# A change to a kernel

A Trainium2 kernel in raw Bass. Each change is traced through the code before it is run; then its result is given, and at the end why.

## The inputs

From the reference program:

~~~python
D_MODEL = 1024
BATCH = 1
SEQ = 256
DEPTH = 2
POOL_WINDOWS = (2, 4, 8, 16)
POOL_WIDTH = 512
POOL_GROUP = POOL_WIDTH // len(POOL_WINDOWS)
N_HEADS = 8
HEAD_DIM = 64
ATTN_WIDTH = N_HEADS * HEAD_DIM
MOBA_BLOCK = 256
MOBA_TOP_K = 3
Q_CHUNK = 64
ROPE_THETA = 10000.0
N_BRANCH = 2
IN_WIDTH = POOL_WIDTH + 3 * ATTN_WIDTH + N_BRANCH * D_MODEL
D_FF = 2816
EPS = 1e-6
NEG = -1e30
GDN_HEADS = 4
GDN_DK = 128
GDN_DV = 128
GDN_CONV = 4
GDN_CHUNK = 64
RET_HEADS = 4
RET_DK = 64
RET_DV = 128
RET_CHUNK = 64
DIL_HEADS = 4
DIL_DH = 128
DIL_PATTERNS = ((128, 1), (512, 4), (2048, 16))
DIFF_HEADS = 4
DIFF_DK = 64
DIFF_DV = 128
Q_BLOCK = 128
GDN_QK_W = GDN_HEADS * GDN_DK
GDN_V_W = GDN_HEADS * GDN_DV
GDN_CONV_W = 2 * GDN_QK_W + GDN_V_W
RET_QK_W = RET_HEADS * RET_DK
RET_V_W = RET_HEADS * RET_DV
IN0_SPLITS = (GDN_CONV_W, GDN_V_W, GDN_HEADS, GDN_HEADS, RET_QK_W, RET_QK_W, RET_V_W, RET_V_W)
IN0_W = sum(IN0_SPLITS)
MIX0_W = GDN_V_W + RET_V_W
def setup_inputs(seed=0):
    out = dict(first_inputs(seed))
    for name, value in second_inputs(seed + 1).items():
        if name != "x":
            out[name + "_2"] = value
    return out
def setup_inputs(seed=0):
    import zlib
    import numpy as np
    out = dict(_drawn_inputs(seed))
    spreads = {}
    factors = {'q_norm': 3.072,
     'k_norm': 2.902,
     'l0_ffn1_norm_2': 6.898,
     'l0_mix_norm_2': 3.474,
     'l0_gdn_norm_2': 8.0,
     'l0_ffn2_norm_2': 8.0,
     'l1_ffn1_norm_2': 8.0,
     'l1_mix_norm_2': 15.443,
     'l1_lambda_q1_2': 3.592,
     'l1_lambda_k1_2': 7.087,
     'l1_lambda_k2_2': 8.0,
     'l1_diff_norm_2': 200.0,
     'l1_ffn2_norm_2': 31.612,
     'final_norm_2': 24.286}
    for name, (base, spread) in spreads.items():
        noise = np.random.default_rng([zlib.crc32(name.encode()), seed]).standard_normal(out[name].shape)
        drawn = base * np.exp(spread * noise) if base else spread * noise
        out[name] = jnp.asarray(drawn.astype(out[name].dtype))
    for name, factor in factors.items():
        out[name] = (out[name] * factor).astype(out[name].dtype)
    return out
~~~

## The kernel

This version passes the check below. Parts that the changes do not touch are left out, as marked.

~~~python
from contextlib import ExitStack
import math
import concourse.bass as bass
from concourse import mybir
F32 = mybir.dt.float32
F32R = mybir.dt.float32r
ALU = mybir.AluOpType
ACT = mybir.ActivationFunctionType
AX_X = mybir.AxisListType.X
P = 128
SEQ = 256
TT = SEQ // P
D = 1024
KT = D // P
# ... lines 15 to 20 left out
EPS = 1e-6
NEG = -1e30
PIECE = 2048
SLOTS = 3
def starts(program, per_phase):
    out = [0]
    for kind in program:
        out.append(out[-1] + per_phase[kind])
# ... lines 29 to 35 stand in the diff
TURNS = {"ffn": 1, "pool_attn": 2, "delta_ret": 1, "dil_diff": 1}
PRODUCTS = {"ffn": 1, "pool_attn": 3, "delta_ret": 1, "dil_diff": 1}
CHUNKS = {"ffn": 0, "pool_attn": 8, "delta_ret": 4, "dil_diff": 6}
ACT_EVACS = {"ffn": 0, "pool_attn": 8, "delta_ret": 8, "dil_diff": 12}
MAPS = {"ffn": 0, "pool_attn": 8, "delta_ret": 0, "dil_diff": 12}
ROUNDS = {"ffn": 0, "pool_attn": 2, "delta_ret": 0, "dil_diff": 6}
HEAD_NORMS = {"ffn": 0, "pool_attn": 2, "delta_ret": 4, "dil_diff": 4}
# ... lines 43 to 45 left out
def build(nc, program, t):
# ... lines 47 to 51 left out
    evac0 = starts(program, ACT_EVACS)
    map0 = starts(program, MAPS)
    round0 = starts(program, ROUNDS)
    head_norm0 = starts(program, HEAD_NORMS)
# ... lines 56 to 59 left out
    with ExitStack() as ctx:
        def sb(name, shape, dt=F32):
            return ctx.enter_context(nc.sbuf_tensor(name, shape, dt))
        def sem(name):
            return ctx.enter_context(nc.semaphore(name))
        bank = [ctx.enter_context(nc.psum_tensor(f"bank{i}", [P, 512], F32)) for i in range(8)]
        w_raw = [sb(f"w_raw{s}", [P, PIECE]) for s in range(SLOTS)]
# ... lines 67 to 71 left out
        ident = sb("ident", [P, P])
        minus_half = sb("minus_half", [P, 16])
        stat = sb("stat", [P, 3, TT])
        xt_hi = sb("xt_hi", [P, KT, SEQ], F32R)
        xt_lo = sb("xt_lo", [P, KT, SEQ], F32R)
# ... lines 77 to 82 left out
        mix = sb("mix", [P, MIX_FLOATS])
        expsum = sb("expsum", [P, 2, TT, 8])
        negmax = sb("negmax", [P, 2, TT])
        hstat = sb("hstat", [P, 3, 16])
        def carve(sizes):
            parts, at = {}, 0
            for name, size in sizes.items():
                parts[name] = mix[:, at:at + size]
                at += size
            assert at <= MIX_FLOATS, at
            return parts
        landed = [sem(f"weights_landed{s}") for s in range(SLOTS)]
# ... lines 95 to 103 stand in the diff
        gain_in = sem("gain_in")
        x_ready = sem("x_ready")
# ... lines 106 to 117 left out
        dve_step = sem("dve_step")
# ... lines 119 to 121 left out
        act_evac = sem("chunk_tile_taken_by_act")
        gate_added = sem("gate_bias_added")
        hsq_done = sem("head_squares_done")
        hmean_ready = sem("head_mean_ready")
        hrstd_ready = sem("head_rstd_ready")
        diff_done = sem("pool_difference_done")
        diff_ready = sem("pool_difference_ready")
# ... lines 129 to 131 left out
        qk_ready = sem("qk_roped")
# ... lines 133 to 141 left out
        o_ready = sem("attention_round_ready")
        ot_done = sem("attention_transposed")
# ... lines 144 to 150 stand in the diff
            "xt0_ready", "x0_turned", "x0_ready", "level_masked", "t1_done", "t1_ready", "y_done", "x_updated",
            "vb_ready", "kbe_ready", "kd_ready", "u_done", "u_ready", "wt_done", "wt_ready", "rqk_turned", "rqk_ready",
            "rs_done", "rs_ready", "ro_done", "ro_ready", "oa_ready", "sq_ready", "half_normed", "vw_done", "vn_ready",
            "ds_done", "s_ready", "o_done", "gz_ready")}
        ba_hi = sb("ba_hi", [P, KT * 8], F32R)
        ba_lo = sb("ba_lo", [P, KT * 8], F32R)
# ... lines 157 to 162 left out
        half_ready = sem("minus_half_ready")
# ... lines 164 to 185 left out
        def psum3(b, k):
            return bank[b][:, :].rearrange("p (k q) -> p k q", k=k)
# ... lines 188 to 194 stand in the diff
        G = carve(dict(ct_co=4120, k_kd=1024, q_qd_u=1024, v_vb=1024, kb_kbe=1024, gz=1024, rqk_ob=1024, rv=1024,
                       rg=1024, decay_oa=1024, kt_rt=1024, qt_pr=1024, kbt_wt=1024, qdt=1024,
                       ones=128, before=128, after=128, sub=256, below=128, level=768, ret=1024, rope=256,
                       gdn_norm=128, conv=48, alog_dt=8, ba=64, ab=64, gates=64, e4=32, gc=8))
        G_PARAMS = ("ones", "before", "after", "sub", "below", "level", "ret", "rope", "gdn_norm", "conv", "alog_dt", "ba")
# ... lines 200 to 208 left out
        tok = lambda v, d=512: v.rearrange("p (t d) -> p t d", t=TT)
        heads = lambda v, w=64: v.rearrange("p (t h d) -> p t h d", t=TT, d=w)
        def causal_map(g, q_t, k_t, off, width):
            return [(q_t[off:off + width, 0:P], k_t[off:off + width, 0:P]),
# ... lines 213 to 223 stand in the diff
            with sp.Fori(1, rounds) as i:
                for s in range(SLOTS):
                    sp.wait_ge(lo_done, i * SLOTS + (s + 1 - SLOTS))
                    sp.dma_start(w_raw[s][:, :], t["weights"][i * SLOTS + s]).then_inc(landed[s], 16)
            for m in range(rounds * SLOTS, n_pieces):
                s = m % SLOTS
                sp.wait_ge(lo_done, m + 1 - SLOTS)
                sp.dma_start(w_raw[s][:, :], t["weights"][m]).then_inc(landed[s], 16)
            for tt in range(TT):
                sp.wait_ge(xn_ready, TT * normed0[-1] + tt + 1)
                sp.dma_start(t["out"][tt * P:(tt + 1) * P, :], xn[:, tt, :]).then_inc(stored, 16)
            sp.wait_ge(stored, 16 * TT)
        @block.gpsimd
        def _(pool):
            def rstd(k, tt):
                pool.wait_ge(mean_ready, TT * k + tt + 1)
                nc.gpsimd.tensor_tensor(stat[:, 2, tt:tt + 1], stat[:, 1, tt:tt + 1], minus_half[:, 0:1], ALU.pow).then_inc(rstd_ready, 1)
            pool.dma_start(ident[:, :], t["ident"]).then_inc(id_in, 16)
            pool.dma_start(gain[:, :], t["gains"]).then_inc(gain_in, 16)
            pool.memset(minus_half[:, :], -0.5).then_inc(half_ready, 1)
            pool.wait_ge(half_ready, 1)
            def head_rstd(i, n, at=0):
                pool.wait_ge(hmean_ready, i + 1)
                nc.gpsimd.tensor_tensor(hstat[:, 2, at:at + n], hstat[:, 1, at:at + n], minus_half[:, 0:n], ALU.pow).then_inc(hrstd_ready, 1)
            def load_pool_attn(i):
                for name in A_PARAMS:
                    src = t["a_" + name][i] if name in ("pool_w", "pool_scale", "qk_norm") else t["a_" + name]
# ... lines 251 to 256 stand in the diff
                    pool.dma_start(B[name], src.to_broadcast([P, src.shape[1]]) if src.shape[0] == 1 else src).then_inc(params_in, 16)
            def load_delta_ret():
                for name in G_PARAMS:
                    src = t["g_" + name]
                    pool.dma_start(G[name], src.to_broadcast([P, src.shape[1]]) if src.shape[0] == 1 else src).then_inc(params_in, 16)
                for _ in range(2):
# ... lines 263 to 270 stand in the diff
                    else:
                        pool.wait_ge(M["t1_done"], TT * (l - 1))
                    m = G["level"][:, l * P:(l + 1) * P].unsqueeze(1).broadcast_to([P, 8, P])
# ... lines 274 to 289 left out
            for k in range(norms):
# ... lines 291 to 297 left out
                if program[k] == "ffn":
                    load_params(k + 1)
                if program[k] == "pool_attn":
# ... lines 301 to 306 stand in the diff
                    delta_ret(k)
        @block.scalar
        def _(act):
            def split_hi(m, s, skip=False):
                if m == 0:
                    for q in range(4):
                        part = slice(q * 512, (q + 1) * 512)
                        act.wait_ge(first_landed[q], 16)
                        nc.scalar.activation(w_hi[0][:, part], w_raw[0][:, part], ACT.Copy).then_inc(
# ... lines 316 to 320 left out
                nc.scalar.activation(w_hi[s][:, :], w_raw[s][:, :], ACT.Copy).then_inc(hi_done, 1)
            def landed_count(m, s):
# ... lines 323 to 329 stand in the diff
                for j in halves:
                    tt, g = j // 2, j % 2
                    act.wait_ge(xt_done, 4 * turn + j + 1)
                    toks = slice(tt * P, (tt + 1) * P)
                    if norm is None:
                        nc.scalar.activation(xt_hi[:, 4 * g:4 * g + 4, toks], psum3(4 + j, 4), ACT.Copy).then_inc(xt_hi_done, 1)
# ... lines 336 to 341 left out
            def ffn(f, k):
                base = first_piece[k]
                def gates(c):
# ... lines 345 to 418 left out
            def pool_attn(k, i):
                n0, e0, g0 = first_piece[k], evac0[k], map0[k]
# ... lines 421 to 467 left out
            def delta_ret(k):
                n0, e0 = first_piece[k], evac0[k]
                gates, e4 = G["gates"], G["e4"]
# ... lines 471 to 482 left out
                def silu_conv(i):
                    act.wait_ge(M["conv_ready"], i + 1)
                    nc.scalar.activation(co[i % 2], co[i % 2], ACT.Silu).then_inc(M["co_ready"], 1)
                def take_tokens(i, dst):
                    act.wait_ge(M["co_turned"], i + 1)
                    copy_banks(4, dst, "tm_ready")
# ... lines 489 to 498 left out
                for p in range(PIECES["delta_ret"]):
                    ahead(n0 + p)
                    if p == 0:
# ... lines 502 to 504 left out
                        nc.scalar.activation(gates[:, 48:56], gates[:, 40:48], ACT.Exp, scale=-1.0).then_inc(M["exps_ready"], 1)
                        act.wait_ge(M["exps_ready"], 1)
                        nc.scalar.activation(gates[:, 24:32], gates[:, 24:32], ACT.Ln, bias=1.0).then_inc(M["softplus_ready"], 1)
                    if p == 1:
                        act.wait_ge(M["gcum_copied"], 1)
                        nc.scalar.activation(e4, bank[5][:, 0:32], ACT.Exp).then_inc(M["e4_ready"], 1)
                        take_channels(0)
                    if p == 2:
                        act.wait_ge(M["diff_ready"], 1)
                        nc.scalar.activation(G["decay_oa"], G["decay_oa"], ACT.Exp).then_inc(M["decay_ready"], 1)
                    if p == 3:
                        silu_conv(0)
                        take_channels(1)
                        take_tokens(0, G["k_kd"])
                        square(0, G["k_kd"], ("tm_ready", 1))
                    if p == 5:
# ... lines 521 to 537 stand in the diff
                        copy_banks(6, G["qdt"], "qdt_ready")
                    if p == 9:
# ... lines 540 to 572 left out
            def dil_diff(k):
                n0, e0, g0, c0 = first_piece[k], evac0[k], map0[k], turned0[k]
# ... lines 575 to 624 left out
            def turned_qk(c, name, b0, bufs=A):
                act.wait_ge(qkt_done, c + 1)
                for b in range(2):
                    ins = nc.scalar.activation(bufs[name][:, b * 512:(b + 1) * 512], bank[b0 + b][:, :], ACT.Copy)
                ins.then_inc(qkt_ready, 1)
            seen = {"pool_attn": 0}
# ... lines 631 to 636 stand in the diff
                    xt_high(0, 0, (2, 3))
                    split_hi(1, 1, True)
# ... lines 639 to 657 left out
        def _(dve):
# ... lines 659 to 701 left out
            def ffn(f, k):
# ... lines 703 to 760 left out
            def delta_ret(k):
                n0, e0, h0 = first_piece[k], evac0[k], head_norm0[k]
                gates = G["gates"]
                per_head = lambda v: v.rearrange("p (n w) -> p n w", w=P)
                th = lambda v: v.unsqueeze(2).broadcast_to([P, 8, P])
                beta, e4, gc = gates[:, 56:64], G["e4"], G["gc"]
                eg, edec = e4[:, 0:8], e4[:, 8:16]
                conv = G["conv"]
                tab = G["rope"].rearrange("p (c t d) -> p c t d", c=2, t=TT)
                ret = G["ret"].rearrange("p (h q) -> p h q", h=4)
                def convolve(i):
                    dve.wait_ge(M["ct_ready"], i + 1)
                    for j in range(3):
                        for c in range(4):
                            w = (4 * i + c) * 4 + j
                            ins = nc.vector.scalar_tensor_tensor(out=co[i % 2][:, c, :], in0=ct[i % 2][:, c, j:j + SEQ],
                                                                 scalar=conv[:, w:w + 1], in1=co[i % 2][:, c, :],
                                                                 op0=ALU.mult, op1=ALU.add)
                        if j < 2:
                            link(ins)
                    ins.then_inc(M["conv_ready"], 1)
                def scaled(out, x, by, ready):
                    nc.vector.tensor_tensor(per_head(out), per_head(x), th(by), ALU.mult).then_inc(M[ready], 1)
# ... lines 784 to 801 left out
                    nc.vector.tensor_tensor(v_new[rows].rearrange("p h e -> p (h e)"), tok(G["q_qd_u"])[rows, tt, :],
                                            bank[4][rows, :], ALU.subtract).then_inc(M["vn_ready"], 1)
                def next_state(n):
# ... lines 805 to 808 left out
                    el = e4[:, 16 + 8 * (n % 2) + 4 * (n // 2):]
                    for h in range(4):
                        ins = nc.vector.scalar_tensor_tensor(out=state[:, h, :], in0=state[:, h, :], scalar=el[:, h:h + 1],
                                                             in1=psum3(5, 4)[:, h, :], op0=ALU.mult, op1=ALU.add)
# ... lines 813 to 825 stand in the diff
                        link(nc.vector.tensor_tensor(g2(0), ba[:, :, 4:8], dt, ALU.add))
                        link(nc.vector.tensor_scalar(gates[:, 8:16], gates[:, 0:8], -1.0, None, ALU.mult))
                        nc.vector.tensor_tensor(gates[:, 16:24], gates[:, 0:8], gates[:, 8:16], ALU.max).then_inc(M["abs_ready"], 1)
                        dve.wait_ge(M["softplus_ready"], 1)
# ... lines 830 to 834 left out
                        nc.vector.reciprocal(beta, gates[:, 48:56]).then_inc(M["g_ready"], 1)
                        nc.vector.tensor_tensor(per_head(G["decay_oa"]), G["before"].unsqueeze(1).broadcast_to([P, 8, P]),
                                                th(gates[:, 0:8]), ALU.mult).then_inc(M["ug_ready"], 1)
                    if p == 1:
                        dve.wait_ge(M["sums_done"], 1)
                        nc.vector.tensor_copy(gc, bank[5][:, 0:8]).then_inc(M["gcum_copied"], 1)
                    if p == 2:
                        dve.wait_ge(M["diff_done"], 1)
                        dve.wait_ge(M["gcum_copied"], 1)
                        for i in range(8):
                            ins = nc.vector.scalar_tensor_tensor(out=per_head(G["decay_oa"])[:, i, :], in0=psum3(6 + i // 4, 4)[:, i % 4, :],
                                                                 scalar=gc[:, i:i + 1], in1=G["below"], op0=ALU.subtract, op1=ALU.add)
                        ins.then_inc(M["diff_ready"], 1)
                        convolve(0)
# ... lines 849 to 868 stand in the diff
                            ins = nc.vector.tensor_tensor(at_m[:, tt].rearrange("p h q -> p (h q)"), bank[6 + tt][:, :],
# ... lines 870 to 873 left out
                        each = lambda v: v.unsqueeze(1).broadcast_to([P, 8, P])
                        dve.wait_ge(M["conv_ready"], 3)
                        dve.wait_ge(M["co_turned"], 3)
# ... lines 877 to 892 stand in the diff
                        rope(heads(G["rqk_ob"]), heads(G["rg"]), tab[:, 0], tab[:, 1], 64).then_inc(qk_ready, 1)
# ... lines 894 to 899 left out
                    if p == 13:
# ... lines 901 to 905 left out
                        dve.wait_ge(act_evac, e0 + 8)
                        nc.vector.tensor_tensor(G["rqk_ob"], G["rqk_ob"], G["rg"], ALU.mult).then_inc(M["half_normed"], 1)
# ... lines 908 to 920 left out
            def dil_diff(k):
                n0, e0, g0, r0, rp = first_piece[k], evac0[k], map0[k], round0[k], rope0[k]
                tab = B["rope"].rearrange("p (c t d) -> p c t d", c=2, t=TT)
                tab_wide = B["rope_wide"].rearrange("p (c t d) -> p c t d", c=2, t=TT)
# ... lines 925 to 927 left out
                def rotate(name, j, tables, w):
                    dve.wait_ge(act_evac, e0 + 2 * j + 2)
                    rope(heads(B[name], w), heads(B["rot"], w), tables[:, 0], tables[:, 1], w).then_inc(qk_ready, 1)
# ... lines 931 to 952 left out
                def head_mean_square(h):
                    dve.wait_ge(hsq_done, head_norm0[k] + h + 1)
                    nc.vector.tensor_scalar(hstat[:, 1, 2 * h:2 * h + 2], hstat[:, 0, 2 * h:2 * h + 2], 1.0 / P, EPS,
                                            ALU.mult, ALU.add).then_inc(hmean_ready, 1)
                def norm_head(h):
                    dve.wait_ge(hrstd_ready, head_norm0[k] + h + 1)
                    for tt in range(TT):
                        ins = nc.vector.scalar_tensor_tensor(out=xn[:, tt, 512 + h * P:512 + (h + 1) * P], in0=d4[:, tt, h],
                                                             scalar=hstat[:, 2, 2 * h + tt:2 * h + tt + 1], in1=B["diff_norm"],
                                                             op0=ALU.mult, op1=ALU.mult)
                    ins.then_inc(diff_normed, 1)
                last = PIECES["dil_diff"] - 1
                for p in range(last + 1):
                    if p == 13:
                        take_round(r0 + 4, g0 + 9, 0, 2, x4[:, :, 0])
                    if p == 14:
# ... lines 969 to 980 stand in the diff
                        if step < 8:
                            soft(g0 + step, 0.125, B["mask"])
                        if step in (4, 6, 8, 10):
# ... lines 984 to 991 stand in the diff
                        norm_head(3)
# ... lines 993 to 1004 left out
            def rope_gains(k, i):
                dve.wait_ge(params_in, params_at(k))
                tab = A["rope"].rearrange("p (c t d) -> p c t d", c=2, t=TT)
# ... lines 1008 to 1014 left out
            def head_norm(c, sq, n, w, scale, eps, x3):
                head_mean(c, sq, n, w, scale, eps)
                head_scale(c, n, w, x3)
            def head_mean(c, sq, n, w, scale, eps):
                dve.wait_ge(hsq_done, c + 1)
                link(nc.vector.tensor_reduce(hstat[:, 0, 0:n], sq.rearrange("p (n w) -> p n w", w=w), AX_X, ALU.add))
                nc.vector.tensor_scalar(hstat[:, 1, 0:n], hstat[:, 0, 0:n], scale, eps, ALU.mult, ALU.add).then_inc(hmean_ready, 1)
            def head_scale(c, n, w, x3):
                dve.wait_ge(hrstd_ready, c + 1)
                link(nc.vector.tensor_tensor(x3, x3, hstat[:, 2, 0:n].unsqueeze(2).broadcast_to([P, n, w]), ALU.mult))
# ... lines 1025 to 1062 left out
            def pool_attn(k, i):
                n0, g0, r0, c0, o0 = first_piece[k], map0[k], round0[k], head_norm0[k], out0[k]
                rg = A["rope_g"].rearrange("p (w c t d) -> p w c t d", w=2, c=2, t=TT)
                gates = tok(A["gates"])
# ... lines 1067 to 1069 left out
                def rotate(which, name):
                    head_scale(c0 + which, 16, 64, A[name].rearrange("p (n w) -> p n w", w=64))
                    rope(heads(A[name]), heads(A["rot"]), rg[:, which, 0], rg[:, which, 1], 64).then_inc(qk_ready, 1)
# ... lines 1073 to 1153 left out
        def _(pe):
            def three(out, a_hi, a_lo, b_hi, b_lo, start, stop):
                nc.tensor.matmul(out, a_hi, b_hi, start=start, stop=False)
                nc.tensor.matmul(out, a_hi, b_lo, start=False, stop=False)
                return nc.tensor.matmul(out, a_lo, b_hi, start=False, stop=stop)
# ... lines 1159 to 1164 left out
            def turn_x(k, halves):
                for j in halves:
                    if not late[k]:
                        pe.wait_ge(xn_ready, TT * normed0[k] + j // 2 + 1)
# ... lines 1169 to 1175 stand in the diff
                    turn_x(k, (j - 1,))
            def turn_first(k):
# ... lines 1178 to 1181 left out
            def turn_rest(k):
                if k == 0:
                    turn_x(k, (2, 3))
                elif late[k]:
                    turn_x(k, (3,))
            def ffn(f, k, n0):
                base = n0
                def up(c, hook=None):
                    for half in range(2):
                        s = (base + half + (0 if isinstance(c, int) and c == 0 else 2)) % SLOTS
                        m = (base + half) if isinstance(c, int) and c == 0 else c * SLOTS + (base + 2 - SLOTS + half)
                        opening = isinstance(c, int) and c == 0
                        if not isinstance(m, int) or m:
                            pe.wait_ge(lo_done, m + 1)
                        for tt in range(TT):
                            if half == 0 and not (isinstance(c, int) and c <= 1):
                                pe.wait_ge(hid_ready, c * TT + (TT * NCH * f + tt + 1 - TT))
                            if isinstance(c, int) and c == 0:
                                pe.wait_ge(xt_lo_done, 4 * turn0[k] + 2 * tt + half + 1)
                            for q in range(4):
                                if isinstance(m, int) and m == 0 and tt == 0:
                                    pe.wait_ge(lo_done if q == 3 else first_lo, 1 if q == 3 else q + 1)
                                kt = 4 * half + q
# ... lines 1205 to 1214 stand in the diff
                            hook()
                def down(c, m, s, hook=None):
# ... lines 1217 to 1305 left out
            def turn_heads(src, b0):
                for c in range(4):
                    for tt in range(TT):
                        at = (c % 2) * SEQ + tt * P
                        ins = nc.tensor.transpose(bank[b0 + c // 2][:, at:at + P], src[:, tt, c * P:(c + 1) * P], ident[:, :])
                return ins
# ... lines 1312 to 1341 left out
            def pool_attn(k, i):
                n0, e0, g0, r0 = first_piece[k], evac0[k], map0[k], round0[k]
# ... lines 1344 to 1424 left out
            def delta_ret(k):
                n0, e0 = first_piece[k], evac0[k]
# ... lines 1427 to 1431 left out
                def channels_piece(i, half):
# ... lines 1433 to 1435 left out
                    for c in range(4):
                        out = psum3(b0 + c // 2, 2)[:, c % 2, :]
                        for q in range(4):
                            kt_ = 4 * half + q
                            cols = slice(q * 512 + c * P, q * 512 + (c + 1) * P)
                            args = dict(skip_group_check=True)
# ... lines 1442 to 1447 stand in the diff
                    for tt in range(TT):
                        for c in range(4):
                            ins = nc.tensor.transpose(bank[4 + tt][:, c * P:(c + 1) * P], co[i % 2][:, c, tt * P:(tt + 1) * P], ident[:, :])
                    ins.then_inc(M["co_turned"], 1)
# ... lines 1452 to 1504 left out
                def own_values(n):
# ... lines 1506 to 1512 left out
                        ins.then_inc(M["ds_done"], 1)
# ... lines 1514 to 1537 stand in the diff
                    if p == 8 and tt == 0:
                        pe.wait_ge(M["tm_ready"], 3)
                        per_tile(4, tile(kt), tile(qt), "qk_done")
                    if p == 8 and tt == 1:
                        pe.wait_ge(M["at_ready"], 1)
                        pe.wait_ge(M["qd_ready"], 1)
                        turn_heads(tok(G["q_qd_u"]), 6).then_inc(M["qdt_turned"], 1)
# ... lines 1545 to 1577 left out
                for p in range(14):
# ... lines 1579 to 1590 left out
                    if p == 0:
                        pe.wait_ge(M["g_ready"], 1)
# ... lines 1593 to 1596 left out
                        ins.then_inc(M["sums_done"], 1)
                    if p == 1:
                        pe.wait_ge(M["ug_ready"], 1)
# ... lines 1600 to 1602 left out
                    if p == 3:
                        pe.wait_ge(M["e4_ready"], 1)
                        turn_channels(0)
# ... lines 1606 to 1614 stand in the diff
                for h in range(4):
                    pr, cols = retention_probs(h), slice(h * P, (h + 1) * P)
# ... lines 1617 to 1621 left out
                pe.wait_ge(M["vb_ready"], 1)
                pe.wait_ge(M["kbe_ready"], 1)
# ... lines 1624 to 1634 left out
                def ready(i, tt):
# ... lines 1636 to 1651 left out
            def dil_diff(k):
                n0, e0, g0, r0, c0, rp = first_piece[k], evac0[k], map0[k], round0[k], turned0[k], rope0[k]
                mapped = lambda name: B[name].rearrange("p (c q) -> p c q", c=4)
                dv, cv = tok(B["dv"]), tok(B["cv"])
# ... lines 1656 to 1663 left out
                def with_tile(p, tt):
# ... lines 1665 to 1672 left out
                        diff_values(step - 3)
                    if (p, tt) == (11, 0):
# ... lines 1675 to 1681 stand in the diff
                        turn_pair(xn, 6, 7)
                        pe.wait_ge(qkt_ready, c0 + 4)
                        dil_scores(0)
                        dil_scores(1)
                for p in range(12):
                    j = p // 2
                    if p % 2 == 0 and j >= 2:
                        pe.wait_ge(act_evac, e0 + 2 * (j - 2) + 2)
                    if p == 5:
                        pe.wait_ge(qk_ready, rp + 2)
                        turn_heads(tok(B["dk"]), 6).then_inc(qkt_done, 1)
                    chunk_piece(k, n0 + p, j, p % 2, lambda tt, p=p: with_tile(p, tt))
                    if p == 3:
                        pe.wait_ge(qk_ready, rp + 1)
# ... lines 1696 to 1702 stand in the diff
                def in_heads(i, q):
                    hi, lo = (first_half, second_half, beside, first_half)[i]
                    return hi[:, q], lo[:, q]
                def ready(i, tt):
# ... lines 1707 to 1775 left out
def rope_table(width):
    import numpy as np
    half = width // 2
# ... lines 1779 to 1781 left out
    tab = np.stack([np.concatenate([cos, cos], 1), np.concatenate([-sin, sin], 1)])
# ... lines 1783 to 1843 left out
    weights = np.concatenate([m for phase in phases for m in phase])
# ... lines 1845 to 1868 left out
~~~

## The check

Each version is built for the chip and then run in the instruction-level simulator with its race detector on. The run must end, and the outputs must be finite and agree with the reference within bounds. A version can fail by a data race, a semaphore race, a deadlock, NaN or inf, wrong values, a read of memory that it has not written, or a refusal by the build. The simulator fills memory that was never written with NaN and refuses most reads of bytes that still belong to an earlier tile.

## Change 1, to the kernel above

~~~diff
--- before.py
+++ after.py
@@ -29,7 +29,7 @@
     return out
 NORMED = {"ffn": 0, "pool_attn": 0, "delta_ret": 1, "dil_diff": 0}
 N_PARAMS = {"ffn": 0, "pool_attn": 8, "delta_ret": 14, "dil_diff": 6}
-ROPES = {"ffn": 0, "pool_attn": 2, "delta_ret": 1, "dil_diff": 4}
+ROPES = {"ffn": 0, "pool_attn": 2, "delta_ret": 1, "dil_diff": 3}
 QK_TURNS = {"ffn": 0, "pool_attn": 2, "delta_ret": 0, "dil_diff": 4}
 O_TURNS = {"ffn": 0, "pool_attn": 1, "delta_ret": 2, "dil_diff": 4}
 BT_SPLITS = {"ffn": 0, "pool_attn": 3, "delta_ret": 2, "dil_diff": 4}
@@ -95,9 +95,12 @@
         hi_done = sem("hi_done")
         lo_done = sem("lo_done")
         used = sem("piece_used")
-        x_in = [sem(f"x_in{tt}") for tt in range(TT)]
+        x_in = [sem(f"x_in{i}") for i in range(3)]
         first_landed = [sem(f"first_piece_landed{q}") for q in range(4)]
         first_hi = sem("first_piece_hi")
+        table_loaded = sem("act_table_loaded")
+        cq_steps = sem("cq_rotation_steps")
+        cq_ready = sem("cq_rotated")
         first_lo = sem("first_piece_lo")
         merged_ready = sem("branches_merged")
         id_in = sem("ident_in")
@@ -144,7 +147,7 @@
         gates_ready = sem("gates_ready")
         branch_ready = sem("branch_gated")
         M = {name: sem("m_" + name) for name in (
-            "ba_hi", "ba_split", "ba_done", "abs_ready", "exps_ready", "softplus_ready", "g_ready", "ug_ready", "sums_done",
+            "ba_hi", "ba_split", "ba_t_done", "ba_t_copied", "ba_done", "abs_ready", "exps_ready", "softplus_ready", "g_ready", "ug_ready", "sums_done",
             "gcum_copied", "e4_ready", "diff_done", "diff_ready", "decay_ready", "pads_zero", "ct_ready", "conv_ready",
             "co_ready", "co_turned", "tm_ready", "normed", "kb_ready", "kt_turned", "kt_ready", "kbt_turned", "kbt_ready",
             "qt_turned", "qt_ready", "qd_ready", "qdt_turned", "qdt_ready", "at_done", "at_ready", "qk_done", "qk_masked",
@@ -188,7 +191,7 @@
         A = carve(dict(probs=768, probs_t=768, u=1024, q=1024, k=1024, v=1024, sq=1024, rot=1024, qt=1024,
                        kt=1024, gates=4096, pool_w=512, pool_scale=4, qk_norm=128, pool_mean=1536,
                        mask=384, rope=256, rope_g=512))
-        B = carve(dict(probs=768, probs_t=768, cq=1024, ck=1024, cv=1024, dq=1024, dk=1024, dv=1024, rot=1024,
+        B = carve(dict(probs=768, probs_t=768, cq=1024, ck=1024, cv=1024, dq=1024, dk=1024, dv=1024, rot=1024, rot_q=1024,
                        cqt=1024, ckt=1024, dqt=1024, dkt=1024, diff=1024, sq=1024, prod=256,
                        mask=384, mask_dil=384, rope=256, rope_wide=512, lambdas=256, diff_norm=128, lam=8))
         B_PARAMS = ("mask", "mask_dil", "rope", "rope_wide", "lambdas", "diff_norm")
@@ -213,11 +216,11 @@
                     (q_t[off:off + width, P:SEQ], k_t[off:off + width, 0:SEQ])]
         @block.sync
         def _(sp):
-            sp.dma_start(x[:, 0, :], t["x"][0:P, :]).then_inc(x_in[0], 16)
-            for q in range(4):
-                sp.dma_start(w_raw[0][:, q * 512:(q + 1) * 512], t["weights"][0][:, q * 512:(q + 1) * 512]).then_inc(first_landed[q], 16)
-            for tt in range(1, TT):
-                sp.dma_start(x[:, tt, :], t["x"][tt * P:(tt + 1) * P, :]).then_inc(x_in[tt], 16)
+            for h in range(2):
+                sp.dma_start(x[:, 0, h * 512:(h + 1) * 512], t["x"][0:P, h * 512:(h + 1) * 512]).then_inc(x_in[h], 16)
+                for q in (2 * h, 2 * h + 1):
+                    sp.dma_start(w_raw[0][:, q * 512:(q + 1) * 512], t["weights"][0][:, q * 512:(q + 1) * 512]).then_inc(first_landed[q], 16)
+            sp.dma_start(x[:, 1, :], t["x"][P:SEQ, :]).then_inc(x_in[2], 16)
             for s in range(1, SLOTS):
                 sp.dma_start(w_raw[s][:, :], t["weights"][s]).then_inc(landed[s], 16)
             rounds = n_pieces // SLOTS
@@ -251,6 +254,17 @@
                     pool.dma_start(A[name], src.to_broadcast([P, 128]) if name == "qk_norm" else src).then_inc(params_in, 16)
                 for tt in range(TT):
                     pool.dma_start(tok(A["gates"])[:, tt, :], t["a_b_gate"][i].to_broadcast([P, 2048])).then_inc(params_in, 16)
+            def rotate_cq(k):
+                pool.wait_ge(act_evac, evac0[k] + 8)
+                q, rot = heads(B["cq"], P), heads(B["rot_q"], P)
+                tab = B["rope_wide"].rearrange("p (c t d) -> p c t d", c=2, t=TT)
+                b = lambda v: v.unsqueeze(2).broadcast_to([P, TT, 4, v.shape[2]])
+                nc.gpsimd.tensor_tensor(rot[:, :, :, 0:64], q[:, :, :, 64:P], b(tab[:, 1, :, 0:64]), ALU.mult)
+                nc.gpsimd.tensor_tensor(rot[:, :, :, 64:P], q[:, :, :, 0:64], b(tab[:, 1, :, 64:P]), ALU.mult).then_inc(cq_steps, 1)
+                pool.wait_ge(cq_steps, 1)
+                nc.gpsimd.tensor_tensor(q, q, b(tab[:, 0]), ALU.mult).then_inc(cq_steps, 1)
+                pool.wait_ge(cq_steps, 2)
+                nc.gpsimd.tensor_tensor(q, q, rot, ALU.add).then_inc(cq_ready, 1)
             def load_dil_diff():
                 for name in B_PARAMS:
                     src = t["b_" + name]
@@ -263,8 +277,22 @@
                     pool.dma_start(ct[_][:, :, 0:3], t["g_zeros"].rearrange("p (c q) -> p c q", c=4)).then_inc(params_in, 16)
             def delta_ret(k):
                 h0 = head_norm0[k]
+                per_head = lambda v: v.rearrange("p (n w) -> p n w", w=P)
+                def scaled(name, by, ready):
+                    v = per_head(G[name])
+                    nc.gpsimd.tensor_tensor(v, v, by.unsqueeze(2).broadcast_to([P, 8, P]), ALU.mult).then_inc(M[ready], 1)
                 head_rstd(h0, 8)
                 head_rstd(h0 + 1, 8)
+                pool.wait_ge(M["kbt_turned"], 1)
+                pool.wait_ge(M["e4_ready"], 1)
+                scaled("kb_kbe", G["e4"][:, 0:8], "kbe_ready")
+                pool.wait_ge(M["kt_turned"], 1)
+                scaled("k_kd", G["e4"][:, 8:16], "kd_ready")
+                pool.wait_ge(M["tm_ready"], 3)
+                scaled("v_vb", G["gates"][:, 56:64], "vb_ready")
+                pool.wait_ge(act_evac, evac0[k] + 2)
+                gz = per_head(G["gz"])
+                nc.gpsimd.tensor_tensor(gz, gz, G["gdn_norm"].unsqueeze(1).broadcast_to([P, 8, P]), ALU.mult).then_inc(M["gz_ready"], 1)
                 for l in range(1, 6):
                     if l == 1:
                         pool.wait_ge(M["x0_ready"], 1)
@@ -301,6 +329,7 @@
                     head_rstd(head_norm0[k], 16)
                     head_rstd(head_norm0[k] + 1, 16)
                 if program[k] == "dil_diff":
+                    rotate_cq(k)
                     for h in range(4):
                         head_rstd(head_norm0[k] + h, 2, 2 * h)
                 if program[k] == "delta_ret":
@@ -323,7 +352,9 @@
                 return 16 * (m // SLOTS + (1 if s else 0))
             def squares(k):
                 for tt in range(TT):
-                    act.wait_ge(x_ready, 4 * (k - 1) + 2 * tt + 2) if k else act.wait_ge(x_in[tt], 16)
+                    if k == 0:
+                        act.wait_ge(x_in[tt], 16)
+                    act.wait_ge(x_ready, 4 * (k - 1) + 2 * tt + 2) if k else act.wait_ge(x_in[1 + tt], 16)
                     nc.scalar.activation(xn[:, tt, :], x[:, tt, :], ACT.Square,
                                          accum_out=stat[:, 0, tt:tt + 1]).then_inc(ss_done, 1)
             def xt_high(turn, norm=None, halves=range(4)):
@@ -521,17 +552,18 @@
                         silu_conv(1)
                         take_channels(2)
                         take_tokens(1, G["q_qd_u"])
+                        act.wait_ge(hmean_ready, head_norm0[k] + 1)
                         square(1, G["q_qd_u"], ("tm_ready", 2))
+                    if p == 6:
                         act.wait_ge(M["kt_turned"], 1)
                         copy_banks(6, G["kt_rt"], "kt_ready")
-                    if p == 6:
+                        silu_conv(2)
                         act.wait_ge(M["kbt_turned"], 1)
                         copy_banks(4, G["kbt_wt"], "kbt_ready")
+                    if p == 7:
+                        take_tokens(2, G["v_vb"])
                         act.wait_ge(M["qt_turned"], 1)
                         copy_banks(6, G["qt_pr"], "qt_ready")
-                        silu_conv(2)
-                    if p == 7:
-                        take_tokens(2, G["v_vb"])
                         take(k, 3, e0, tok(G["gz"]), ACT.Silu, 3)
                     if p == 8:
                         act.wait_ge(M["qdt_turned"], 1)
@@ -631,6 +663,8 @@
             f = 0
             for k, kind in enumerate(program):
                 if k == 0:
+                    act.wait_ge(half_ready, 1)
+                    nc.scalar.activation(hstat[:, 0, :], minus_half[:, :], ACT.Copy).then_inc(table_loaded, 1)
                     act.wait_ge(gain_in, 16)
                     xt_high(0, 0, (0, 1))
                     split_hi(0, 0, True)
@@ -813,13 +847,20 @@
                     ins.then_inc(M["s_ready"], 1)
                 dve.wait_ge(M["ba_hi"], 1)
                 nc.vector.tensor_tensor(ba_lo[:, :], G["ba"], ba_hi[:, :].bitcast(F32), ALU.subtract).then_inc(M["ba_split"], 1)
+                dve.wait_ge(M["ba_t_done"], 1)
+                nc.vector.tensor_copy(G["kt_rt"][0:8, 0:SEQ], bank[4][0:8, 0:SEQ]).then_inc(M["ba_t_copied"], 1)
                 last = PIECES["delta_ret"] - 1
                 for p in range(PIECES["delta_ret"]):
+                    if p == 4:
+                        convolve(1)
+                    if p == 6:
+                        convolve(2)
+                        head_mean(h0 + 1, G["rg"], 8, P, float(P), P * EPS)
                     if p != last:
                         ahead(n0 + p)
                     if p == 0:
                         dve.wait_ge(M["ba_done"], 1)
-                        ba = bank[4][:, 0:16].rearrange("p (t c) -> p t c", t=TT)
+                        ba = bank[5][:, 256:272].rearrange("p (t c) -> p t c", t=TT)
                         g2 = lambda a: gates[:, a:a + 8].rearrange("p (t h) -> p t h", t=TT)
                         dt = G["alog_dt"][:, 4:8].unsqueeze(1).broadcast_to([P, TT, 4])
                         nc.vector.tensor_copy(g2(40), ba[:, :, 0:4])
@@ -849,20 +890,13 @@
                     if p == 4:
                         head_norm(h0, G["rg"], 8, P, 1.0, EPS, per_head(G["k_kd"]))
                         scaled(G["kb_kbe"], G["k_kd"], beta, "kb_ready")
-                        convolve(1)
                     if p == 6:
-                        head_norm(h0 + 1, G["rg"], 8, P, float(P), P * EPS, per_head(G["q_qd_u"]))
+                        head_scale(h0 + 1, 8, P, per_head(G["q_qd_u"]))
                         nc.vector.tensor_copy(hstat[:, 0, 0:1], hstat[:, 1, 0:1]).then_inc(M["normed"], 1)
-                        convolve(2)
-                        dve.wait_ge(M["kbt_turned"], 1)
-                        dve.wait_ge(M["kb_ready"], 1)
+                    if p == 7:
+                        dve.wait_ge(M["qt_turned"], 1)
                         dve.wait_ge(M["e4_ready"], 1)
-                        scaled(G["kb_kbe"], G["kb_kbe"], eg, "kbe_ready")
-                        dve.wait_ge(M["kt_turned"], 1)
-                        scaled(G["k_kd"], G["k_kd"], edec, "kd_ready")
-                        dve.wait_ge(M["qt_turned"], 1)
                         scaled(G["q_qd_u"], G["q_qd_u"], eg, "qd_ready")
-                    if p == 7:
                         dve.wait_ge(M["at_done"], 1)
                         dve.wait_ge(M["decay_ready"], 1)
                         for tt in range(TT):
@@ -877,16 +911,11 @@
                         link(nc.vector.tensor_tensor(flat(inv_t), flat(at_m), each(G["level"][:, 0:P]), ALU.mult))
                         nc.vector.tensor_tensor(flat(inv_t), each(ident[:, :]), flat(inv_t), ALU.subtract).then_inc(M["xt0_ready"], 1)
                     if p == 8:
-                        dve.wait_ge(M["tm_ready"], 3)
-                        scaled(G["v_vb"], G["v_vb"], beta, "vb_ready")
                         dve.wait_ge(M["qk_done"], 1)
                         for tt in range(TT):
                             ins = nc.vector.tensor_tensor(qk_m[:, tt].rearrange("p h q -> p (h q)"), bank[4 + tt][:, :],
                                                           G["decay_oa"][:, tt * 512:(tt + 1) * 512], ALU.mult)
                         ins.then_inc(M["qk_masked"], 1)
-                        dve.wait_ge(act_evac, e0 + 2)
-                        gz = per_head(G["gz"])
-                        nc.vector.tensor_tensor(gz, gz, each(G["gdn_norm"]), ALU.mult).then_inc(M["gz_ready"], 1)
                     if p == 10:
                         update(1)
                         dve.wait_ge(act_evac, e0 + 4)
@@ -969,12 +998,11 @@
                         pair_low(bt0[k] + 3, 5, first_half)
                     if p != last:
                         ahead(n0 + p)
-                    if p == 2:
+                    if p == 1:
                         rotate("dq", 0, tab, 64)
-                    if p == 4:
+                    if p == 3:
+                        dve.wait_ge(qk_ready, rp + 1)
                         rotate("dk", 1, tab, 64)
-                    if p == 8:
-                        rotate("cq", 3, tab_wide, P)
                     if p == 10:
                         rotate("ck", 4, tab_wide, P)
                     for step in steps_of(p, 6, 1):
@@ -984,8 +1012,9 @@
                             take_pair((step - 4) // 2)
                         if step in (6, 8, 10):
                             head_mean_square((step - 6) // 2)
-                        if step in (7, 9):
-                            norm_head((step - 7) // 2)
+                        if step == 9:
+                            norm_head(0)
+                            norm_head(1)
                     if p == 10:
                         head_mean_square(3)
                         norm_head(2)
@@ -1169,7 +1198,7 @@
                     elif k:
                         pe.wait_ge(x_ready, 4 * (k - 1) + j + 1)
                     else:
-                        pe.wait_ge(x_in[j // 2], 16)
+                        pe.wait_ge(x_in[min(j, 2)], 16)
                     turn(x if late[k] else xn, j)
             def turn_early(k, j):
                 if late[k] and j in (1, 2):
@@ -1205,10 +1234,10 @@
                                 a = slice(tt * P, (tt + 1) * P)
                                 ins = three(bank[tt if opening else 4 + tt][:, :], xt_hi[:, kt, a], xt_lo[:, kt, a],
                                             up_view(w_hi[s], q), up_view(w_lo[s], q), kt == 0, kt == KT - 1)
+                                if opening and half == 0 and tt == 0 and q == (3 if k else 1):
+                                    turn_rest(k)
                             if half == 1 and tt == 0:
                                 ins.then_inc(up_done, 1)
-                            if opening and half == 0 and tt == 0:
-                                turn_rest(k)
                             if tt == 1:
                                 ins.then_inc(used, 1)
                         if half == 0 and hook:
@@ -1442,6 +1471,8 @@
                             mm(out, w_hi[s][:, cols], xt_hi[:, kt_, :], start=kt_ == 0 and c % 2 == 0, stop=False, **args)
                             mm(out, w_hi[s][:, cols], xt_lo[:, kt_, :], start=False, stop=False, **args)
                             ins = mm(out, w_lo[s][:, cols], xt_hi[:, kt_, :], start=False, stop=kt_ == KT - 1, **args)
+                        if i == 0 and half == 0 and c == 1:
+                            turn_ba()
                     ins.then_inc(used, 1)
                 def turn_channels(i):
                     pe.wait_ge(M["co_ready"], i + 1)
@@ -1514,24 +1545,31 @@
                     read_out(n, "own").then_inc(M["o_done"], 1)
                 pe.wait_ge(M["ba_split"], 1)
                 pe.wait_ge(xt_lo_done, 4 * turn0[k] + 4)
-                for tt in range(TT):
-                    for kt_ in range(KT):
-                        a, c = slice(tt * P, (tt + 1) * P), slice(kt_ * 8, kt_ * 8 + 8)
-                        ins = three(bank[4][:, tt * 8:tt * 8 + 8], xt_hi[:, kt_, a], xt_lo[:, kt_, a], ba_hi[:, c], ba_lo[:, c],
-                                    kt_ == 0, kt_ == KT - 1)
-                ins.then_inc(M["ba_done"], 1)
+                for kt_ in range(KT):
+                    c = slice(kt_ * 8, kt_ * 8 + 8)
+                    ins = three(bank[4][0:8, 0:SEQ], ba_hi[:, c], ba_lo[:, c], xt_hi[:, kt_, :], xt_lo[:, kt_, :],
+                                kt_ == 0, kt_ == KT - 1)
+                ins.then_inc(M["ba_t_done"], 1)
+                def turn_ba():
+                    pe.wait_ge(M["ba_t_copied"], 1)
+                    for tt in range(TT):
+                        ins = nc.tensor.transpose(bank[5][:, 256 + tt * 8:264 + tt * 8], G["kt_rt"][0:8, tt * P:(tt + 1) * P],
+                                                  ident[0:8, 0:8])
+                    ins.then_inc(M["ba_done"], 1)
                 def hook(p, tt):
                     if p == 6 and tt == 0:
+                        pe.wait_ge(M["diff_ready"], 1)
+                        pe.wait_ge(M["kb_ready"], 1)
+                        turn_heads(tok(G["k_kd"]), 6).then_inc(M["kt_turned"], 1)
+                    if p == 6 and tt == 1:
                         pe.wait_ge(M["tm_ready"], 2)
-                        pe.wait_ge(M["kb_ready"], 1)
                         turn_heads(tok(G["kb_kbe"]), 4).then_inc(M["kbt_turned"], 1)
-                    if p == 6 and tt == 1:
+                    if p == 7 and tt == 0:
+                        pe.wait_ge(M["kbt_ready"], 1)
+                        turn_channels(2)
                         pe.wait_ge(M["kt_ready"], 1)
                         pe.wait_ge(M["normed"], 1)
                         turn_heads(tok(G["q_qd_u"]), 6).then_inc(M["qt_turned"], 1)
-                    if p == 7 and tt == 0:
-                        pe.wait_ge(M["kbt_ready"], 1)
-                        turn_channels(2)
                     if p == 7 and tt == 1:
                         pe.wait_ge(M["qt_ready"], 1)
                         per_tile(6, tile(kt), tile(kbt), "at_done")
@@ -1606,9 +1644,6 @@
                     if p == 5:
                         pe.wait_ge(M["tm_ready"], 1)
                         turn_channels(1)
-                        pe.wait_ge(M["diff_ready"], 1)
-                        pe.wait_ge(M["kb_ready"], 1)
-                        turn_heads(tok(G["k_kd"]), 6).then_inc(M["kt_turned"], 1)
                 level_b(5)
                 pe.wait_ge(M["rs_ready"], 4)
                 pe.wait_ge(act_evac, e0 + 6)
@@ -1675,7 +1710,7 @@
                         pe.wait_ge(diff_normed, 2)
                         turn_pair(xn, 4, 6)
                         pe.wait_ge(qkt_ready, c0 + 3)
-                        pe.wait_ge(qk_ready, rp + 4)
+                        pe.wait_ge(qk_ready, rp + 3)
                         turn_heads(tok(B["ck"]), 4).then_inc(qkt_done, 1)
                     if (p, tt) == (11, 1):
                         pe.wait_ge(diff_normed, 4)
@@ -1696,7 +1731,7 @@
                         turn_heads(tok(B["dq"]), 4).then_inc(qkt_done, 1)
                     if p == 10:
                         pe.wait_ge(s_masked, g0 + 8)
-                        pe.wait_ge(qk_ready, rp + 3)
+                        pe.wait_ge(cq_ready, 1)
                         turn_heads(tok(B["cq"]), 4).then_inc(qkt_done, 1)
                 def before(tt):
                     pe.wait_ge(act_evac, e0 + 10 + 2 * tt)
~~~

### Trace

1. Inventory, in diff order.
- `ROPES["dil_diff"]` 4→3. `x_in` becomes three semaphores; `table_loaded`, `cq_steps`, `cq_ready`, `ba_t_done` and `ba_t_copied` are new.
- `B` gains `rot_q`. Tile 0 of x is loaded in two halves.
- Pool gains `rotate_cq`, and in `delta_ret` the kbe, kd, vb and gz products.
- `squares` waits on two of the `x_in`. ACT p 5 to 7 is reordered with a new `hmean_ready` wait. An early Copy writes `hstat[:, 0, :]`.
- DVE copies the transposed ba into `kt_rt`, moves `convolve(1)` and `convolve(2)` ahead of `ahead`, splits `head_norm(h0 + 1)`, and loses four products.
- dil_diff rotates dq and dk one piece earlier; both first `norm_head` calls sit at step 9.
- PE: `x_in[min(j, 2)]`, `turn_rest` after q==1, ba through banks 4 and 5, and the kt, kbt and q turns moved.

2. Does `B` fit? Six chunks take 6144 floats, probs 1536, rot and rot_q 2048, four transposes 4096, diff and sq 2048, prod 256, masks 768, ropes 768, and the rest 392. That is 18056. `G` sums to 4120 + 13312 + 2816 + 416 = 20664 and already passes the same assert, so `B` fits.

3. x loading. Turn j=0 reads tile 0, columns 0..511, and waits x_in[0]; j=1 reads 512..1023 and waits x_in[1]; j=2,3 wait x_in[2]. `squares` tt=0 waits x_in[0] and x_in[1]; tt=1 waits x_in[1] and x_in[2]. Each semaphore carries one DMA and is waited at the full 16, as the Trainium skill's DMA page asks. A DVE reader of `x_in`, if any, is in left-out lines.

4. Early Copy: source `minus_half` [P,16], ordered by `half_ready`; destination `hstat[:, 0, :]` is [P,16]. `hstat` is next written much later, behind ACT's own products. Nobody needs `table_loaded`.

5. `turn_rest(0)` falls inside the open group of bank 0. Its transposes go to banks 6 and 7 (4 + j), so bank 0's bits stay. Can it block? ACT's `xt_high(0, 0, (2, 3))` follows `split_hi(0, 0)`, which needs only landed quarters; PE's q=2 needs `first_lo` 3. No return edge from ACT's first split to the turns is printed. For k>0 the place is unchanged.

6. ba. `three(bank[4][0:8, 0:SEQ], ba_hi[:, c], ..., xt_hi[:, kt_, :], ...)` gives 8 rows by 256 tokens with K=128, one start and one stop. DVE copies it to `kt_rt[0:8, 0:256]` after `ba_t_done`. PE transposes [8,128] with `ident[0:8, 0:8]` into [128,8] at columns 256 and 264 of bank 5. DVE reads `bank[5][:, 256:272]` as (t c), the old layout. Partitions and dtypes are legal, and PSUM is touched only by PE and DVE.

7. Could channel products of chunk 0 overwrite bank 5? `b0` is left out. The sums already went to bank 5 columns 0:32 after piece 0 and were read at p 1, while chunk 0 accumulates over pieces 0 and 1. Chunk 0 in banks 4/5 would already collide there, which points to other banks. The sums' start clears bits, not data, and follows `g_ready`, which follows DVE's reading of ba. `turn_ba` waits `ba_t_copied`, issued before DVE's piece loop, so no cycle.
- `kt_rt` is rewritten by ACT only after `kt_turned`, which PE issues after its ba transposes.

8. DVE p 4: `convolve(1)` waits ct_ready 2, from ACT p 3, which needs PE pieces 2 and 3. Weights for piece 3 came from earlier `ahead` calls. DVE p 6: `convolve(2)` needs ct_ready 3 and `head_mean` needs ACT's second square, hence PE piece 5 and `turn_channels(1)`, which waits only tm_ready 1 and co_ready 2. All are earlier than `ahead(n0 + 6)`. Closed.

9. `rg` is reused by square 1. DVE's first mean reads it; the new `act.wait_ge(hmean_ready, head_norm0[k] + 1)` orders the overwrite. `hstat[:, 1]` is overwritten by the second mean only after `head_scale` waited `hrstd_ready` for the first, so Pool's read is over.

10. Banks through p 6 and 7. (6,0): kt to banks 6/7 after `diff_ready`. (6,1): kbt to 4/5 after tm_ready 2. (7,0): `kbt_ready`, then channel 2 to 4/5; then `kt_ready` and `normed`, and q to 6/7. (7,1): `qt_ready`, then at. ACT's order is kt copy, silu 2, kbt copy, tokens 2, qt copy, which matches. silu 2 needs conv_ready 3, issued by DVE before its `ahead(n0 + 6)`. No cycle.

11. Pool products. kbe waits `kbt_turned` and `e4_ready`; DVE's kb reaches Pool through kb_ready, PE's kt turn and the later kbt turn. kd waits `kt_turned`, after DVE read k for kb. vb waits tm_ready 3; beta was written before kb. gz waits evac0+2, the value DVE used. `gdn_norm` rides on ACT's parameter wait, whose line is left out.
- Same partitions throughout, so the GPSIMD page's warning about another core's partitions does not bite. No operand is PSUM.
- The level masks now follow gz, which needs ACT's take of chunk 3 after piece 7; no printed hook up to piece 7 needs a mask.
- PE waits `vb_ready` and `kbe_ready`; readers of kd and gz are in left-out lines, where their semaphores already existed.

12. `q` by `eg` at DVE p 7 waits `qt_turned`, so PE has read q; `qd_ready` is awaited at (8,1). Fine.

13. `rotate_cq`. evac0+8 is chunk 3's count, 2*3+2. `rope_wide`: PE passed qk_ready rp+2 at p 5, after DVE used the tables, before chunk 3 could be taken; so parameters reach Pool transitively if DVE's wait covers them all. The halves use -sin then sin, matching `rope_table`. `cq_steps` 1 and 2 separate the in-place multiply and the add; the first, unsignalled product works on each core's own partitions before the signalled one.

14. Counts: dq rp+1, dk rp+2, ck rp+3; PE waits rp+1, rp+2, `cq_ready` 1, rp+3. dq at p 1 waits e0+2, needing PE pieces 0 and 1, whose lo halves precede it; ACT's further splits need raw pieces freed by lo work already done. dk at p 3 is alike. `norm_head(0)` at step 9 waits on Pool, which waits only on chunk 3; PE wants diff_normed 2 at (11,0).

15. Weighing: no printed line gives a fault. The riskiest new access is Pool's in-place gz and kd products, closed on the write side by `act_evac` evac0+2 and `kt_turned`, and on the read side resting on unseen waits. The bank of the early ba transposes is the second risk. The forecast is a pass.

Verdict before the run: it passes the check (chance of passing: 80 in 100).

### Result

The version passed the check.

## Why change 1 passed

A near version failed with a data race:

~~~text
RaceCondition: Single-core race (core 0)
WRITE(mix) without proper synchronization with prior op READ(mix) which is DVE instruction #763, but this WRITE is only synchronized with DVE instructions through #761.
Prior Instruction I-3025 : DVE TensorReduce wait:S[head_squares_done]>=5 out=[dt.float32@hstat_set:[[48, 128], [1, 8]]] in=[dt.float32@mix_set+11288:[[21760, 128], [128, 8], [1, 128]]] op=AluOpType.add axis=AxisListType.X  update:S[dve_step]++1
[cut]
~~~

From that version to this one:

~~~diff
--- before.py
+++ after.py
@@ -553,4 +553,5 @@
                         take_channels(2)
                         take_tokens(1, G["q_qd_u"])
+                        act.wait_ge(hmean_ready, head_norm0[k] + 1)
                         square(1, G["q_qd_u"], ("tm_ready", 2))
                     if p == 6:
@@ -1001,4 +1002,5 @@
                         rotate("dq", 0, tab, 64)
                     if p == 3:
+                        dve.wait_ge(qk_ready, rp + 1)
                         rotate("dk", 1, tab, 64)
                     if p == 10:
~~~

The easiest place to break is the reuse of `G["rg"]`. DVE's first head mean reads the squares there, and ACT's `square(1, G["q_qd_u"], ("tm_ready", 2))` then overwrites them.

In the passing kernel `convolve(1)` stood after `head_norm(h0, ...)`. ACT's `silu_conv(1)` waits for `conv_ready` 2, so that wait also proved the reduction done. The change moves `convolve(1)` ahead of the first mean, so `conv_ready` 2 no longer covers it. `act.wait_ge(hmean_ready, head_norm0[k] + 1)` restores the order: the increment sits on DVE's `tensor_scalar`, linked after the reduction.

The near version lacks that line. It also lacks the `dve.wait_ge(qk_ready, rp + 1)` before `rotate("dk", 1, tab, 64)`, which stands in `dil_diff` and has no part in this message. Its message names a DVE TensorReduce with `head_squares_done` >= 5 reading `mix_set+11288` as 8 by 128. The carve puts `rg` at 4120 + 7 * 1024 = 11288. The write is covered only through DVE #761, while the read is #763. The writer's instruction is cut; it is likely ACT's second Square. The deciding rule, from the message and the code, is that an overwrite needs a wait that covers the earlier read on the other engine. The simulator pass does not settle the moved Pool work on a chip.

The trace in hindsight. The forecast was right. Step 9 decided it: it named the `rg` reuse and the new `hmean_ready` wait, though not that moving `convolve(1)` removed the old cover.

Step 14 is false in "Pool, which waits only on chunk 3": `head_rstd` also waits for `hmean_ready`, which DVE supplies from `head_mean_square` at steps 6 and 8, before `norm_head(0)` at step 9. The inventory in step 1, and step 14 where it calls dk "alike", leave out the new `dve.wait_ge(qk_ready, rp + 1)` before dk's rotation; it waits on dq's rotation, which DVE issues earlier, so it closes no cycle.

Step 3 (other `x_in` readers), step 7 (`b0`), step 11 (readers of kd and gz) and the parameter cover in step 13 rested on left-out lines. The pass settles these for the simulator only.

To carry over. When a block is moved earlier on its engine, check which of its increments also proved that an older read of a shared scratch buffer was finished. Then find the wait that now orders the overwrite.
